# A change to a kernel

A Trainium2 kernel in raw Bass for eight cores. Each change is traced through the code before it is run; then its result is given, and at the end why.

## The inputs

From the reference program:

~~~python
D_MODEL = 1024
BATCH = 8
SEQ = 2048
DEPTH = 2
DEC_BATCH = 128
DEC_SEQ = 1
A_WIDTH = D_MODEL * 3 // 8
A_DK = 64
A_DV = 64
A_HEADS = A_WIDTH // A_DK
B_WIDTH = D_MODEL * 3 // 8
B_DV = 64
B_HEADS = B_WIDTH // B_DV
B_DK = B_DV // 2
B_QK = B_HEADS * B_DK
GLA_RANK = 16
GLA_TAU = 16.0
C_WIDTH = D_MODEL - A_WIDTH - B_WIDTH
C_GROUP = 16
C_GROUPS = C_WIDTH // C_GROUP
C_STATE = 64
MIX_WIDTH = A_WIDTH + B_WIDTH + C_WIDTH
CHUNK = 64
NORM_EPS = 1e-6
IN_SIZES = (A_WIDTH, A_WIDTH, A_WIDTH, A_WIDTH, B_QK, B_QK, B_WIDTH, B_WIDTH, GLA_RANK, C_WIDTH, C_WIDTH)
IN_TOTAL = sum(IN_SIZES)
def setup_inputs(seed: int = 0) -> dict:
    key = jax.random.key(seed)
    ks = jax.random.split(key, 32)
    f32 = jnp.float32
    def nrm(k, shape, scale):
        return jax.random.normal(k, shape, f32) * scale
    log_dt = jax.random.uniform(ks[20], (DEPTH, C_GROUPS), f32,
                                minval=math.log(1e-3), maxval=math.log(1e-1))
    a_im = math.pi * jnp.arange(C_STATE, dtype=f32)
    return {
        'x_prompt': nrm(ks[0], (BATCH, SEQ, D_MODEL), 1.0),
        'x_sample': nrm(ks[1], (DEC_BATCH, DEC_SEQ, D_MODEL), 1.0),
        'state_hgrn': nrm(ks[2], (DEPTH, DEC_BATCH, A_HEADS, A_DK, A_DV), 0.5),
        'state_gla': nrm(ks[3], (DEPTH, DEC_BATCH, B_HEADS, B_DK, B_DV), 1.0),
        'state_s5_re': nrm(ks[4], (DEPTH, DEC_BATCH, C_GROUPS, C_STATE), 0.5),
        'state_s5_im': nrm(ks[5], (DEPTH, DEC_BATCH, C_GROUPS, C_STATE), 0.5),
        'norm_g': 1.0 + nrm(ks[6], (DEPTH, D_MODEL), 0.02),
        'w_in': nrm(ks[7], (DEPTH, D_MODEL, IN_TOTAL), D_MODEL ** -0.5),
        'hg_lb_logits': nrm(ks[8], (DEPTH, A_WIDTH), 0.5),
        'hg_norm_g': 1.0 + nrm(ks[9], (DEPTH, A_WIDTH), 0.02),
        'gla_w2': nrm(ks[10], (DEPTH, GLA_RANK, B_QK), GLA_RANK ** -0.5),
        'gla_b2': nrm(ks[11], (DEPTH, B_QK), 0.01),
        'gla_norm_g': 1.0 + nrm(ks[12], (DEPTH, B_WIDTH), 0.02),
        's5_A_re': -0.5 + nrm(ks[13], (DEPTH, C_GROUPS, C_STATE), 0.01),
        's5_A_im': a_im + nrm(ks[14], (DEPTH, C_GROUPS, C_STATE), 0.01),
        's5_B_re': nrm(ks[15], (DEPTH, C_GROUPS, C_STATE, C_GROUP), (2 * C_GROUP) ** -0.5),
        's5_B_im': nrm(ks[16], (DEPTH, C_GROUPS, C_STATE, C_GROUP), (2 * C_GROUP) ** -0.5),
        's5_C_re': nrm(ks[17], (DEPTH, C_GROUPS, C_GROUP, C_STATE), C_STATE ** -0.5),
        's5_C_im': nrm(ks[18], (DEPTH, C_GROUPS, C_GROUP, C_STATE), C_STATE ** -0.5),
        's5_D': nrm(ks[19], (DEPTH, C_WIDTH), 1.0),
        's5_log_dt': log_dt,
        's5_w_glu': nrm(ks[21], (DEPTH, C_WIDTH, C_WIDTH), C_WIDTH ** -0.5),
        's5_b_glu': nrm(ks[22], (DEPTH, C_WIDTH), 0.01),
        'w_out': nrm(ks[23], (DEPTH, MIX_WIDTH, D_MODEL), MIX_WIDTH ** -0.5),
        'final_norm_g': 1.0 + nrm(ks[24], (D_MODEL,), 0.02),
    }
~~~

## The kernel

This version passes the check below. Parts that the changes do not touch are left out, as marked.

~~~python
import math
import numpy as np
import ml_dtypes
from contextlib import ExitStack
import concourse.bass as bass
import concourse.mybir as mybir
from concourse.bass_utils import run_bass_kernel_spmd
F32 = mybir.dt.float32
BF16 = mybir.dt.bfloat16
I32 = mybir.dt.int32
AF = mybir.ActivationFunctionType
ALU = mybir.AluOpType
AX = mybir.AxisListType
NCORES = 8
D = 1024
INT = 3216
EPS = 1e-6
NT = 16
NP = NT // 2
NL = 2
NMT = 5
BUBBLE = 1
C_G = (0, 96, 192, 304)
W_G = (96, 96, 112, 96)
C_FA, C_QA, C_ZC, C_UC, C_IA, C_VB, C_ZA, C_ZB = 400, 784, 1168, 1424, 1680, 2064, 2448, 2832
# ... lines 26 to 32 stand in the diff
for _n, _w in (("Are", 8), ("Aim", 8), ("ldt", 8), ("Br", 128), ("Bi", 128), ("Cr", 128), ("Ci", 128), ("lb0", 3), ("lb1", 3),
               ("gain", 6), ("b2", 2), ("bglu", 2), ("Dc", 2), ("D4", 8), ("lbh0", 64), ("lbh1", 64), ("b2bh", 32)):
    PAR[_n] = (_o, _w)
    _o += _w
NPAR = _o
NCB = 128 + 128 + 520 + 768
NCF = 65 + 9 + 2 + 3
LN_QS = math.log(32 ** -0.5)
TWO_PI = 2.0 * math.pi
def make_consts():
    p = np.arange(128)
    cb = np.zeros((128, NCB), np.float32)
    cb[:, 0:128] = np.eye(128)
    cb[:, 128:256] = p[:, None] <= p[None, :]
    cb[:, 256:776] = (np.arange(520) % 65 != 0)[None, :]
    cb[:, 776:1544] = (np.arange(768) % 128 != 0)[None, :]
    cf = np.zeros((128, NCF), np.float32)
# ... lines 50 to 94 left out
def build():
    nc = bass.Bass("TRN2", target_bir_lowering=False, dynamic_dma_scratch_size=8192)
    es = ExitStack()
    with es:
        NTOK = NT * 128
        NTOT = NT * NL
# ... lines 101 to 229 left out
            o, w = PAR[name]
            return PR[0:rows, o:o + w]
        act_p = Steps(s["act_p"], ["th", "dt", "lnc", "sin", "mag", "Bm0", "Bm1", "Bm2", "Bm3", "Tm0", "Tm1", "Tm2", "Tm3"])
        dve_p = Steps(s["dve_p"], ["dl", "c", "grid", "F", "pow", "Gp", "Tm"])
        pool_p = Steps(s["pool_p"], ["Cm%d" % j for j in range(6)])
        pe_p = Steps(s["pe_p"], ["Bm0", "Bm1", "Bm2", "Bm3", "Tm0", "Tm1", "Tm2", "Tm3"])
        act_s = Steps(s["act_s"], ["sq", "hT", "thn", "q", "v", "qkG", "rb", "z", "vb", "za", "zb", "zc", "uc", "eG", "yg", "th", "mT"])
        dve_s = Steps(s["dve_s"], ["xs", "hk", "gz", "gq", "R0", "R1", "x1", "x1b", "R2", "R3", "ys", "R4", "R5", "R6", "R7", "ms0", "R8", "R9",
                                   "R10", "R11", "ms1", "oc", "ob0", "ob1", "mix", "r0", "r1"])
        pool_s = Steps(s["pool_s"], ["rstd"] + [n + str(k) for k in range(12) for n in "SP"] + ["rs0", "rs1"])
        pe_s = Steps(s["pe_s"], ["xT", "FA", "QA", "IA", "G", "rb", "z", "VB", "ZA", "ZB", "ZC", "UC", "Bu", "y", "gl", "mT", "o0", "o1"])
        SST = [(0, k) for k in range(8)] + [(1, k) for k in range(4)]
        LAST = pos(NP * NL - 1) + 2
        TAIL = (NP, NP)
        def tensor_program(pe):
            own = Own(s["pe_own"])
# ... lines 246 to 252 stand in the diff
                    ri, half = n // 2, n % 2
                    pe.wait_ge(*freed["A%d" % (n % 2)])
                    for q in range(8):
                        i = pe.transpose(bf(A[n % 2])[:, q * 128:(q + 1) * 128],
                                         Gp[:, ri, q, 4 - 4 * half:8 - 4 * half, :].rearrange("p k e -> p (k e)"), ident)
                    i.then_inc(*pe_p.up("Bm%d" % n))
                    freed["A%d" % (n % 2)] = act_p.at("Bm%d" % n, l)
            def tables_T(l):
                pe.wait_ge(*pool_p.at("Cm5", l))
                for n in range(4):
                    pe.wait_ge(*freed["A%d" % (n % 2)])
                    for q in (2 * n, 2 * n + 1):
                        o = A[n % 2][:, (q % 2) * 256:(q % 2) * 256 + 256]
                        for ri in range(2):
                            pe.matmul(o[:, 128:256], lhsT=Gp[:, ri, q, 0:4, :].rearrange("p k e -> p (k e)"),
                                      rhs=Cm[:, ri, q, 1:5, :].rearrange("p k e -> p (k e)"), start=(ri == 0), stop=(ri == 1))
# ... lines 269 to 280 left out
            def x_transposes(T):
                a = BANK["x"]
                pe.wait_ge(s["xs"], T + 1)
                pe.wait_ge(*freed["A%d" % a])
                for k in range(8):
                    i = pe.transpose(bf(A[a])[:, k * 128:(k + 1) * 128], xs[:, k * 128:(k + 1) * 128], ident)
                i.then_inc(s["xT"], 1)
                freed["A%d" % a] = s["hT"], T + 1
            def feature(P, name, n, cols, ready, evac):
                a = BANK[name][n]
                weights_ready(P, ready)
# ... lines 292 to 294 left out
                    for k in range(8):
                        i = pe.matmul(A[a][0:w, b * 256:(b + 1) * 256], lhsT=win[:, k, c:c + w], rhs=hT[P % 2][:, k, :],
                                      start=(k == 0), stop=(k == 7))
                i.then_inc(s[name], 1)
                freed["A%d" % a] = s[evac], 2 * P + n + 1
            def blocks_G(P, part=(0, 1)):
                for n in part:
                    feature(P, "G", n, list(zip(C_G, W_G))[2 * n:2 * n + 2], 8, "GLe")
            def blocks_FA(P):
                feature(P, "FA", 0, [(C_FA, 128), (C_FA + 128, 128)], 8, "thn")
                feature(P, "FA", 1, [(C_FA + 256, 128)], 8, "thn")
            def blocks_QA(P):
                feature(P, "QA", 0, [(C_QA, 128), (C_QA + 128, 128)], 16, "qs")
                feature(P, "QA", 1, [(C_QA + 256, 128)], 16, "qs")
            def blocks_ZU(P):
                feature(P, "ZU", 0, [(C_ZC, 128), (C_ZC + 128, 128)], 16, "ZUe")
# ... lines 311 to 317 stand in the diff
                                  start=(k == 0), stop=(k == 7))
                i.then_inc(s["T%d" % n], 1)
                freed["A%d" % a] = s["T%de" % n], T + 1
            def lg(P):
                pe.wait_ge(s["GLe"], 2 * P + 2)
                pe.wait_ge(s["w2l"], 16 * (P // NP + 1))
                pe.wait_ge(*freed["M"])
                for b in range(2):
                    i = pe.matmul(M[0:96, b * 256:(b + 1) * 256], lhsT=w2s[96:112, b * 96:(b + 1) * 96], rhs=rbT[96:112, :],
                                  tile_position=(96, 0))
                i.then_inc(s["lg"], 1)
                freed["M"] = s["lgx"], P + 1
            def att_H(T):
                P, t = T // 2, slice(T % 2 * 128, T % 2 * 128 + 128)
                pe.wait_ge(s["Hk"], P + 1)
                pe.wait_ge(*freed["R0"])
# ... lines 334 to 432 left out
                    pe.matmul(o, lhsT=T4[:, q, 0, :], rhs=U4[:, r, kc, :, :].rearrange("p h n -> p (h n)"), start=True, stop=False)
                    pe.matmul(o[:, 64:128], lhsT=T4[:, q, 1, :], rhs=U4[:, r, kc, 0, :], start=False, stop=False)
                    for half in range(2):
                        for ri in range(2):
                            i = pe.matmul(o[:, half * 64:half * 64 + 64], lhsT=Cm[:, ri, q, 1 + 4 * half:5 + 4 * half, :].rearrange("p k e -> p (k e)"),
                                          rhs=X[:, ri, q, :], start=False, stop=(half == 1 and ri == 1))
                i.then_inc(s["yq"], 1)
                freed[b] = s["yg"], 2 * Q + kc + 1
            def s5_glu(Q, kc):
                pe.wait_ge(s["y4"], 256 * (Q + 1))
                pe.wait_ge(s["wgll"], 16 * (Q // 4 + 1))
                pe.wait_ge(*freed["S"])
                for k in range(2):
                    i = pe.matmul(S[:, :], lhsT=wgl[:, k, kc * 128:(kc + 1) * 128], rhs=yg[:, k, :], start=(k == 0), stop=(k == 1))
                i.then_inc(s["gl"], 1)
                freed["S"] = s["th"], 2 * Q + kc + 1
# ... lines 449 to 455 stand in the diff
                for k in range(8):
                    w = mixT[:, T % NMT, k, :] if k < 6 else oc[:, k - 6, (T % 4) * 128:(T % 4 + 1) * 128]
                    i = pe.matmul(OB(T, n), lhsT=w, rhs=wout[:, k, n * 512:(n + 1) * 512], start=(k == 0), stop=(k == 7))
                i.then_inc(s["o%d" % n], 1)
                freed[a] = s["r%d" % n], T + 1
            def sample_x(l):
                pe.wait_ge(*dve_s.at("xs", l))
                pe.wait_ge(*freed["A0"])
                for k in range(8):
                    i = pe.transpose(bf(A[0])[:, k * 16:(k + 1) * 16], sxb[:, k * 128:(k + 1) * 128], ident[0:16, 0:16])
                i.then_inc(*pe_s.up("xT"))
                freed["A0"] = act_s.at("hT", l)
            def sample_in(l):
                pe.wait_ge(*act_s.at("hT", l))
                def tok(a, c, n, name, after):
                    pe.wait_ge(*freed["A%d" % a])
# ... lines 472 to 475 left out
                tok(1, C_FA, 384, "FA", "thn")
# ... lines 477 to 542 left out
            for i in range(-2, LAST + 1):
                Pm2, Pm1, P0, P1, P2 = (pair_at(i + d) for d in (-2, -1, 0, 1, 2))
                Qi = P0 // 2 if P0 is not None and P0 % 2 else None
                Qo = Pm1 // 2 if Pm1 is not None and Pm1 % 2 else None
                Qg = Qo if i != NP else None
                G = [i - pos(NP * l) for l in range(NL)]
                if Qo is not None and Qo % 4 < 3:
                    s5_out(Qo, 0)
                    s5_out(Qo, 1)
                if P0 is not None:
                    blk_T(2 * P0, 0)
                    blk_T(2 * P0, 1)
                if Qi is not None:
                    s5_in(Qi, 0)
                if P0 is not None:
                    att_H(2 * P0)
                    k_transposes(2 * P0)
                    blk_T(2 * P0, 2)
                if P1 is not None:
                    blocks_G(P1, (0,))
                if P0 is not None:
                    att_G(2 * P0)
                    state(2 * P0)
                if Qi is not None:
                    s5_in(Qi, 1)
                if P1 is not None:
# ... lines 569 to 574 stand in the diff
                    out_H(2 * P0)
                    out_G(2 * P0)
                    att_H(2 * P0 + 1)
                    k_transposes(2 * P0 + 1)
                if P2 is not None and i != NP:
                    x_transposes(2 * P2)
                if P1 is not None:
                    blocks_FA(P1)
                if Qg is not None:
                    s5_glu(Qg, 0)
                if P0 is not None:
                    att_G(2 * P0 + 1)
                    for n in range(3):
                        blk_T(2 * P0 + 1, n)
                    state(2 * P0 + 1)
                if Qg is not None:
                    s5_glu(Qg, 1)
                for l in range(NL):
                    if G[l] == 4:
                        sample_s5(l)
                if P1 is not None:
                    blocks_QA(P1)
                if P1 is not None:
                    blocks_ZU(P1)
# ... lines 599 to 605 stand in the diff
                    out_H(2 * P0 + 1)
                    out_G(2 * P0 + 1)
                if P0 is not None and P0 % NP == NP - 1:
                    s5_out(P0 // 2, 0)
                    s5_out(P0 // 2, 1)
                for l in range(NL):
                    if G[l] == 2:
                        sample_x(l)
                    elif G[l] == 4:
                        sample_y(l)
                    elif G[l] == 6:
                        sample_glu(l)
                if Pm2 is not None:
                    for n in range(2):
# ... lines 620 to 632 stand in the diff
                    if G[l] == 0:
                        tables_B(l)
                        tables_T(l)
                if G[0] == TAIL[0]:
                    sample_out(0)
        def scalar_program(a):
            own = Own(s["act_own"])
            def act(out, in_, func, **kw):
                return a.activation(out=out, in_=in_, func=func, **kw)
            def silu_set():
                a.preload_act_table_set("silu_and_others")
            def lnexp_set():
                a.preload_act_table_set("natural_log_exp_and_others")
            def tables_lb(l):
                a.wait_ge(*dve_p.at("dl", l))
                act(hs[:, 0:3], hs[:, 0:3], AF.Tanh, scale=0.5)
                act(c1h[:, :], c1h[:, :], AF.Tanh, scale=0.5).then_inc(*act_p.up("th"))
                lnexp_set()
                act(pv(l, "ldt"), pv(l, "ldt"), AF.Exp).then_inc(*act_p.up("dt"))
                a.wait_ge(*dve_p.at("c", l))
                act(lnc[:, :], c1[:, :], AF.Ln).then_inc(*act_p.up("lnc"))
# ... lines 654 to 677 left out
            def square_x(T):
                a.wait_ge(s["ldx"], 16 * (T + 1))
                a.wait_ge(s["xT"], T)
                a.wait_ge(s["sqy"], max(0, T - T % 2 - NT - 8))
                act(xs[:, :], xin[:, :], AF.Square, accum_out=rs_x[:, 0:1]).then_inc(s["sqx"], 1)
            def move_hT(T):
                P, c = T // 2, T % 2
                a.wait_ge(s["xT"], T + 1)
                a.wait_ge(s["T2"], max(0, T - 3))
                act(hT[P % 2][:, :, c * 128:(c + 1) * 128], bf(A[BANK["x"]]).rearrange("p (k t) -> p k t", k=8), AF.Copy).then_inc(s["hT"], 1)
            def tanh_f(P, n):
                b = A[BANK["FA"][n]]
                a.wait_ge(s["FA"], 2 * P + n + 1)
# ... lines 691 to 710 left out
            def move_ZU(P, n):
                Q, h = P // 2, P % 2
                a.wait_ge(s["ZU"], 2 * P + n + 1)
                a.wait_ge(s["oc"], max(0, Q - 1))
                src = A[BANK["ZU"][n]][:, :].rearrange("p (b n s) -> p b s n", b=2, s=8)
# ... lines 716 to 719 left out
            def move_T(T, n):
# ... lines 721 to 723 left out
                if T == NT:
# ... lines 725 to 740 left out
            def move_mix(T):
                a.wait_ge(s["mxT"], T + 1)
                a.wait_ge(s["o1"], max(0, T - NMT + 1))
                if T in (4, NT):
                    a.wait_ge(*dve_p.at("Gp", T // NT))
                    a.wait_ge(*pool_p.at("Cm5", T // NT))
# ... lines 747 to 788 left out
            def tanh_glu(Q, kc):
                a.wait_ge(s["gl"], 2 * Q + kc + 1)
                a.wait_ge(s["oc"], Q)
                a.wait_ge(s["tg"], Q + kc)
                act(th, S[:, :], AF.Tanh, scale=0.5, bias=hbg[:, kc:kc + 1]).then_inc(s["th"], 1)
            def square_y(T, nx):
                a.wait_ge(s["r1"], T + 1)
                a.wait_ge(s["r0"], T + 1)
                a.wait_ge(s["fin"], max(0, T - NT - 1))
                a.wait_ge(s["xT"], nx)
                a.wait_ge(s["sqy"], T - NT)
# ... lines 800 to 806 left out
            def sample_in(l):
                a.wait_ge(*pe_s.at("FA", l))
# ... lines 809 to 850 left out
            def sample_sq2(l):
                a.wait_ge(*dve_s.at("r1", l))
                act(TT[0:16, 0:512].bitcast(BF16), sx, AF.Square, accum_out=ssm[0:16, 0:1]).then_inc(s["ssq2"], 1)
            a.wait_ge(s["ld_c"], 48)
            for i in range(-2, LAST + 1):
                Pm2, Pm1, P0, P1, P2 = (pair_at(i + d) for d in (-2, -1, 0, 1, 2))
                Qo = Pm1 // 2 if Pm1 is not None and Pm1 % 2 else None
                Qg = Qo if i != NP else None
                G = [i - pos(NP * l) for l in range(NL)]
                last = P0 is not None and P0 % NP == NP - 1
                if Qo is not None and Qo % 4 < 3:
                    a.preload_act_table_set("gelu_apprx_tanh_and_others")
                    gelu(Qo, 0)
                    gelu(Qo, 1)
                    for l in range(NL):
                        if G[l] == 6:
# ... lines 867 to 874 stand in the diff
                if P0 is not None:
                    move_k(2 * P0)
                    move_T(2 * P0, 2)
                if P2 is not None and i != NP:
                    square_x(2 * P2)
                if i == -2:
                    tables_lb(0)
                    silu_set()
                for l in range(NL):
                    if G[l] == 2:
                        sample_sq(l)
                if P1 is not None:
                    move_G(P1, 0)
# ... lines 888 to 893 stand in the diff
                    square_y(2 * (Pm2 - 1) + 1, NTOT)
                if P0 is not None:
                    square_o(2 * P0)
                    move_k(2 * P0 + 1)
                if P2 is not None and i != NP:
                    move_hT(2 * P2)
                if P1 is not None:
                    tanh_f(P1, 0)
                    tanh_f(P1, 1)
                if Qg is not None:
                    tanh_glu(Qg, 0)
                if P0 is not None:
                    for n in range(3):
                        move_T(2 * P0 + 1, n)
                if Qg is not None:
                    tanh_glu(Qg, 1)
                if G[1] == TAIL[1]:
                    sample_sq2(1)
                if P2 is not None and i != NP:
                    square_x(2 * P2 + 1)
                if P1 is not None:
                    silu_q(P1, 0)
                    silu_q(P1, 1)
                if P1 is not None:
                    move_ZU(P1, 0)
                    move_ZU(P1, 1)
                for l in range(NL):
                    if G[l] == 6:
                        sample_tanh(l)
                if i == -2:
                    move_hT(2 * P2 + 1)
                    tables_sin(0)
# ... lines 926 to 933 stand in the diff
                    gelu(P0 // 2, 0)
                    gelu(P0 // 2, 1)
                    move_mix(2 * P0)
                else:
                    lnexp_set()
                if P1 is not None:
# ... lines 940 to 952 stand in the diff
                for l in range(NL):
                    if G[l] == 2:
                        sample_hT(l)
                if P2 is not None and i not in (-2, NP):
                    move_hT(2 * P2 + 1)
                nx = NTOT if P2 is None else 2 * P2 + 2
                if Pm2 is not None and Pm2 >= NP and not last:
# ... lines 960 to 967 stand in the diff
                if Pm2 is not None and Pm2 >= NP and not last:
                    square_y(2 * Pm2 + 1, nx)
                for l in range(NL):
                    if G[l] == 2:
                        silu_set()
                        sample_in(l)
                    if G[l] == 0:
                        move_tables(l)
                if G[0] == TAIL[0]:
                    sample_mT(0)
        def vector_program(v):
            own = Own(s["dve_own"])
            def serial(i):
                i.then_inc(*own.up())
                v.wait_ge(*own.now())
            def mul(out, x, y):
# ... lines 984 to 1002 left out
            def tables_lb(l):
                v.wait_ge(s["ldp"], 16 * (l + 1))
                sub(hs[:, 0:3], pv(l, "lb1"), pv(l, "lb0"))
                sub(c1h[:, :], pv(l, "lbh1", 96), pv(l, "lbh0", 96))
                scale(nb2[:, :], pv(l, "b2", 96), -1.0)
                v.tensor_copy(out=b2h[:, :], in_=pv(l, "b2bh", 96))
                v.tensor_copy(out=gcol[:, :], in_=pv(l, "gain")).then_inc(*dve_p.up("dl"))
                v.wait_ge(*act_p.at("th", l))
                if l == 0:
                    v.memset(hs[:, 0:3], -1.0)
                    serial(v.memset(c1h[:, :], -1.0))
                affine(c0[:, :], hs[:, 0:3], 0.25, 0.75)
                affine(nc1[:, :], hs[:, 0:3], 0.25, -0.25)
                affine(c1[:, :], hs[:, 0:3], -0.25, 0.25)
                affine(c0h[:, :], c1h[:, :], 0.25, 0.75)
                affine(c1h[:, :], c1h[:, :], -0.25, 0.25).then_inc(*dve_p.up("c"))
# ... lines 1019 to 1040 left out
            def tables_F(l):
                s1, s2, sm = S1_, S2_, SM[l]
                v.wait_ge(*act_p.at("mag", l))
                e3, m3 = s2[:, 0:520].rearrange(q65, q=8), s1[:, 0:520].rearrange(q65, q=8)
                mul(ER[:, :, :], e3[:, :, 1:65], FR[:, :, 1:65])
                serial(stt(EI[:, :, :], e3[:, :, 1:65], -1.0, FI[:, :, 1:65], ALU.mult, ALU.mult))
                mul(FR[:, :, :], FR[:, :, :], m3)
                mul(FI[:, :, :], FI[:, :, :], m3).then_inc(*dve_p.up("F"))
                Pr, Pi, mg = sm[:, 96:168], sm[:, 168:240], s2[:, 592:664]
                mul(Pr, Pr, mg)
                serial(mul(Pi, Pi, mg))
                scale(sm[:, 240:312], Pr, -1.0)
                scale(sm[:, 312:384], Pi, -1.0).then_inc(*dve_p.up("pow"))
                v.wait_ge(*dve_p.at("pow", l))
                Pr3, Pi3 = Pr.rearrange(k8, k=9), Pi.rearrange(k8, k=9)
                v.tensor_copy(out=a1[:, 0, :], in_=Pr3[:, 1, :])
                v.tensor_copy(out=a1[:, 1, :], in_=Pi3[:, 1, :])
# ... lines 1058 to 1118 left out
            def scale_win(l, c):
                v.wait_ge(s["win%d" % c], 32 * (l + 1))
                for k in range(8):
                    w_ = win[:, k, CHUNKS[c][0]:CHUNKS[c][1]]
                    scale(w_, w_, ng[:, l * 8 + k:l * 8 + k + 1]).then_inc(s["wsc"], 1)
            def scale_wout(l):
                v.wait_ge(s["wout"], 32 * (l + 1))
                for k in range(6):
                    scale2(wout[:, k, :], wout[:, k, :], gcol[:, k:k + 1], 8.0).then_inc(s["wsc"], 1)
            def scans(P):
                l3 = lf[:, :].rearrange("p (j t) -> p j t", j=6)
                g3 = lgp[:, :].rearrange("p (j t) -> p j t", j=4)
                v.wait_ge(s["lf"], P + 1)
                serial(v.tensor_reduce(out=hs[:, :], in_=l3[:, :, 0:64], axis=AX.X, op=ALU.add))
                serial(sub(l3[:, :, 0], l3[:, :, 0], hs[:, :]))
                v.tensor_tensor_scan(out=lf[:, :], data0=hmask, data1=lf[:, :], initial=0.0, op0=ALU.mult, op1=ALU.add).then_inc(s["Hb"], 1)
                v.wait_ge(s["lgp"], P + 1)
                serial(v.tensor_reduce(out=gs[:, :], in_=g3[:, :, 0:64], axis=AX.X, op=ALU.add))
                serial(sub(g3[:, :, 0], g3[:, :, 0], gs[:, :]))
                v.tensor_tensor_scan(out=lgp[:, :], data0=hmask[0:96, 0:512], data1=lgp[:, :], initial=0.0, op0=ALU.mult, op1=ALU.add).then_inc(s["Gb"], 1)
# ... lines 1139 to 1156 left out
            def state_in(T):
                d, c = dd[T // 2 % 2], T % 2
                if T % NT == 0:
# ... lines 1160 to 1257 left out
            def final(T):
                v.wait_ge(s["rsy"], T - NT + 1)
# ... lines 1260 to 1329 left out
            v.memset(attG[64:128, :, :, 0:64], 0.0).then_inc(s["init"], 1)
            v.wait_ge(s["ld_c"], 48)
            v.wait_ge(s["init"], 2)
            for i in range(-2, LAST + 1):
                Pm2, Pm1, P0, P1 = (pair_at(i + d) for d in (-2, -1, 0, 1))
                Qi = P0 // 2 if P0 is not None and P0 % 2 else None
                Qo = Pm1 // 2 if Pm1 is not None and Pm1 % 2 else None
                Qg = Qo if i != NP else None
                G = [i - pos(NP * l) for l in range(NL)]
                last = P0 is not None and P0 % NP == NP - 1
                if i == -2:
                    tables_lb(0)
                    tables_bias(0)
                    tables_EF(0)
                    scale_win(0, 0)
                    tables_F(0)
# ... lines 1346 to 1364 stand in the diff
                    final(2 * (Pm2 - 1))
                if P0 is not None:
                    qk_tilde(P0)
                    state_decay(P0)
                    state_in(2 * P0)
                Pm3 = pair_at(i - 3)
                if P0 is None and Pm3 is not None and Pm3 >= NP:
                    final(2 * Pm3 + 1)
                for l in range(NL):
                    if G[l] == 1:
                        tables_D(l)
                    elif G[l] == 5:
                        sample_read(l, 5)
                    elif G[l] == 7:
                        sample_read(l, 11)
                if P0 is not None:
# ... lines 1381 to 1435 left out
                if last:
                    if P0 < NP:
                        scale_win(1, 0)
                    reduce_o(2 * P0 + 1)
                if Pm2 is not None:
                    residual(2 * Pm2)
                for l in range(NL):
                    if G[l] == 4:
                        sample_read(l, 3)
                    elif G[l] == 6:
                        sample_read(l, 9)
                if P1 is not None and i != NP:
                    scans(P1)
                for l in range(NL):
                    if G[l] == 4:
                        sample_ys(l)
# ... lines 1452 to 1458 stand in the diff
                    if G[l] == 4:
                        sample_read(l, 4)
                    elif G[l] == 6:
                        sample_read(l, 10)
                if P0 is not None and not last:
                    reduce_o(2 * P0 + 1)
                if G[1] == TAIL[1]:
                    sample_final()
                if Pm2 is not None and Pm2 >= NP and not last:
                    final(2 * Pm2)
                for l in range(NL):
                    if G[l] == 3:
# ... lines 1471 to 1478 stand in the diff
        def gpsimd_program(p):
            own = Own(s["pool_own"])
            def serial(i):
                i.then_inc(*own.up())
                p.wait_ge(*own.now())
            def power(out, x, n):
                r, c = x.shape
# ... lines 1486 to 1492 stand in the diff
                for h in range(2):
                    p.dma_start(out=win[:, 4 * h:4 * h + 4, c0_:c1_], in_=w_in[l, :, 4 * h:4 * h + 4, c0_:c1_]).then_inc(s["win%d" % c], 16)
            def weights_out(l):
                p.wait_ge(s["o1"], NT * l)
                if l:
                    p.wait_ge(*pe_s.at("o1", l - 1))
                for h in range(2):
                    p.dma_start(out=wout[:, 4 * h:4 * h + 4, :], in_=w_out[l, :, 4 * h:4 * h + 4, :]).then_inc(s["wout"], 16)
            def weights_gate(l):
                p.wait_ge(s["lg"], NP * l)
                if l:
                    p.wait_ge(*pe_s.at("z", l - 1))
                p.dma_start(out=w2s[96:112, :], in_=w2[l, :, :]).then_inc(s["w2l"], 16)
            def weights_glu(l):
                p.wait_ge(s["gl"], 8 * l)
                if l:
                    p.wait_ge(*pe_s.at("gl", l - 1))
                p.dma_start(out=wgl[:, :, :].rearrange("p k e -> p (k e)"), in_=wglu[l, :, :]).then_inc(s["wgll"], 16)
            def tables_C(l, k0, ri):
                k8, k16 = "p (k q) -> p k q", "p (k q c) -> p k q c"
                p.wait_ge(*dve_p.at("pow", l))
                p.wait_ge(s["yq"], 8 * l)
                sm = SM[l]
                Pr3, Pi3 = sm[:, 96:168].rearrange(k8, k=9), sm[:, 168:240].rearrange(k8, k=9)
                nr3, ni3 = sm[:, 240:312].rearrange(k8, k=9), sm[:, 312:384].rearrange(k8, k=9)
                Cr, Ci = (pv(l, n).rearrange("p (q c) -> p q c", q=8) for n in ("Cr", "Ci"))
                a_, b_ = (t.rearrange(k16, k=3, q=8) for t in PT)
                sh = [128, 3, 8, 16]
                Pa, Xa, Pb, Xb = ((Pr3, Cr, ni3, Ci), (nr3, Ci, ni3, Cr))[ri]
                p.tensor_tensor(out=a_, in0=Pa[:, k0:k0 + 3, :].unsqueeze(3).broadcast_to(sh), in1=Xa.unsqueeze(1).broadcast_to(sh), op=ALU.mult)
                serial(p.tensor_tensor(out=b_, in0=Pb[:, k0:k0 + 3, :].unsqueeze(3).broadcast_to(sh), in1=Xb.unsqueeze(1).broadcast_to(sh),
                                       op=ALU.mult))
                for h in range(2):
                    p_ = slice(64 * h, 64 * h + 64)
                    i = p.tensor_tensor(out=Cm[p_, ri, :, k0:k0 + 3, 16 * h:16 * h + 16].rearrange("p q k c -> p k q c"), in0=a_[p_], in1=b_[p_], op=ALU.add)
                i.then_inc(*pool_p.up("Cm%d" % (k0 // 3 * 2 + ri)))
                p.wait_ge(*pool_p.at("Cm%d" % (k0 // 3 * 2 + ri), l))
# ... lines 1530 to 1550 left out
            def scale_x(T):
                p.wait_ge(s["sqx"], T + 1)
                serial(power(rs_x[:, 1:2], rs_x[:, 0:1], D))
                p.tensor_scalar(out=xs[:, :], in0=xin[:, :], scalar1=rs_x[:, 1:2], scalar2=D ** 0.5, op0=ALU.mult,
                                op1=ALU.mult).then_inc(s["xs"], 1)
# ... lines 1556 to 1559 left out
            def rstd_y(T):
                p.wait_ge(s["sqy"], T - NT + 1)
# ... lines 1562 to 1564 left out
            weights_gate(0)
            weights_glu(0)
            for c in range(2):
                weights_in(0, c)
            p.memset(Gp[:, :, :, :, :].rearrange("p r q k e -> p (r q k e)"), 0.0).then_inc(s["Gz"], 1)
            p.wait_ge(s["init"], 1)
            for i in range(-2, LAST + 1):
                Pm2, P0, P2 = (pair_at(i + d) for d in (-2, 0, 2))
                if i == NP - 1:
                    weights_gate(1)
                    weights_in(1, 0)
                    weights_in(1, 1)
                if i == NP + 2:
                    weights_glu(1)
                    weights_out(1)
                G = [i - pos(NP * l) for l in range(NL)]
                for l in range(NL):
# ... lines 1582 to 1592 stand in the diff
                        power(ssm[0:16, 2:3], ssm[0:16, 0:1], D).then_inc(*pool_s.up("rstd"))
                    elif G[l] == 7:
                        for m in range(2):
                            p.wait_ge(*dve_s.at("ms%d" % m, l))
                            power(ssm[0:96, 5 + m:6 + m], ssm[0:96, 3 + m:4 + m], 64).then_inc(*pool_s.up("rs%d" % m))
                    elif G[l] in (4, 6):
# ... lines 1599 to 1616 stand in the diff
                    if G[l] in (4, 6):
                        sample_state(l, 3 * G[l] - 8)
                        sample_state(l, 3 * G[l] - 7)
                if i == -1:
                    for k0 in (0, 3, 6):
                        for ri in range(2):
                            tables_C(0, k0, ri)
                if i == NP + 1:
                    tables_C(1, 6, 0)
                    tables_C(1, 6, 1)
                if i == NP:
                    p.wait_ge(s["ss_y"], 16)
                    p.memset(Gp[:, :, :, :, :].rearrange("p r q k e -> p (r q k e)"), 0.0).then_inc(s["Gz"], 1)
                last = P0 is not None and P0 % NP == NP - 1
                if G[1] == TAIL[1]:
                    rstd_y(2 * (Pm2 - 1))
                    rstd_y(2 * (Pm2 - 1) + 1)
# ... lines 1634 to 1642 left out
        def sync_program(sp):
# ... lines 1644 to 1647 left out
            def x_load(T):
                l = T // NT
                sp.wait_ge(s["xs"], T)
                if l:
                    sp.wait_ge(s["sty%d" % (T % 2)], 16 * ((T - NT) // 2 + 1))
                sp.dma_start(out=xin[:, :], in_=(y0 if l else xp)[(T % NT) * 128:(T % NT + 1) * 128, :]).then_inc(s["ldx"], 16)
            def r_load(T):
                l = T // NT
                if T < NTOT - 2:
                    sp.wait_ge(s["sty%d" % (T % 2)], 16 * (T // 2))
                else:
                    sp.wait_ge(s["xs"], NTOT)
                    sp.wait_ge(s["T2"], NTOT - 2)
                sp.dma_start(out=XR(T), in_=(y0 if l else xp)[(T % NT) * 128:(T % NT + 1) * 128, :]).then_inc(s[LDR(T)[0]], 16)
            def y_store(T):
                if T >= NT:
                    sp.wait_ge(s["fin"], T - NT + 1)
# ... lines 1665 to 1669 left out
                sp.dma_start(out=dst[(T % NT) * 128:(T % NT + 1) * 128, :], in_=XR(T)).then_inc(s["sty%d" % (T % 2)], 16)
# ... lines 1671 to 1718 left out
                sp.dma_start(out=so_[:, m * 384:(m + 1) * 384], in_=scr_o[m].rearrange("(b h) v -> b (h v)", h=6)).then_inc(s["ldo"], 16)
            sp.dma_start(out=cb[:, :], in_=cb_d[:, :]).then_inc(s["ld_c"], 16)
            sp.dma_start(out=cf[:, :], in_=cf_d[:, :]).then_inc(s["ld_c"], 16)
            sp.dma_start(out=ng[:, :], in_=normg[:, :]).then_inc(s["ld_c"], 16)
            params(0)
            for i in range(-2, LAST + 1):
                Pm2, Pm1, P0, P1, P2 = (pair_at(i + d) for d in (-2, -1, 0, 1, 2))
                G = [i - pos(NP * l) for l in range(NL)]
                if P2 is not None:
                    x_load(2 * P2)
                if i == NP - 1:
                    params(1)
                for l in range(NL):
                    if G[l] == TAIL[l]:
                        sp.wait_ge(s["X"], 4 * l + 4)
                        head_in(l, 0)
                        head_in(l, 1)
# ... lines 1736 to 1741 stand in the diff
                Pm3 = pair_at(i - 3)
                if Pm3 is not None:
                    y_store(2 * Pm3)
                if Pm2 is not None and Pm2 < NP * NL - 1:
                    r_load(2 * Pm2)
                for l in range(NL):
# ... lines 1748 to 1754 stand in the diff
                if Pm2 is not None and Pm2 < NP * NL - 1:
                    r_load(2 * Pm2 + 1)
                for l in range(NL):
                    if G[l] in (4, 6):
                        for k in range(3 * G[l] - 11, 3 * G[l] - 9):
                            state_store(l, k)
                            state_load(l, k + 3)
                if P1 is not None and P1 % 2:
                    u_out(P1 // 2)
                for l in range(NL):
                    if G[l] == 1:
                        sp.wait_ge(s["X"], 4 * l + 1)
                        if l:
                            sp.wait_ge(s["ss_y"], 16)
                        sp.dma_start(out=sx_in, in_=(y0s if l else xsm)[:, :]).then_inc(s["ld_xs"], 16)
                    elif G[l] == 2:
# ... lines 1771 to 1819 left out
def kernel_impl(inp):
# ... lines 1821 to 1870 left out
    y_prompt = np.stack([R[c]["yp"] for c in range(NCORES)], 0).reshape(8, NT * 128, D)
# ... lines 1872 to 1882 left out
~~~

## The check

Each version is built for the chip and then run in the instruction-level simulator with its race detector on. The run must end, and the outputs must be finite and agree with the reference within bounds. A version can fail by a data race, a semaphore race, a deadlock, NaN or inf, wrong values, a read of memory that it has not written, or a refusal by the build. The simulator fills memory that was never written with NaN and refuses most reads of bytes that still belong to an earlier tile.

## Change 1, to the kernel above

~~~diff
--- before.py
+++ after.py
@@ -26,7 +26,7 @@
 COLS = np.concatenate([np.arange(a, b) for a, b in (
     (1536, 1632), (1728, 1824), (1632, 1728), (2688, 2704), (1824, 1920), (384, 768), (0, 384), (2960, 3216),
     (2704, 2960), (768, 1152), (1920, 2304), (1152, 1536), (2304, 2688))])
-CHUNKS = ((0, 784), (784, 1680), (1680, 3216))
+CHUNKS = ((0, 784), (784, 1680), (1680, 2192), (2192, 2704), (2704, 3216))
 BANK = {"T": (0, 1, 0), "G": (1, 0), "FA": (0, 1), "QA": (1, 0), "ZU": (1, 0), "o": (0, 1), "x": 1}
 PAR = {}
 _o = 0
@@ -246,7 +246,7 @@
             freed = {k: (s["Wc"], 0) for k in ("A0", "A1", "M", "S", "R0", "R1", "O")}
             def weights_ready(P, n):
                 if P % NP == 0:
-                    pe.wait_ge(s["wsc"], 30 * (P // NP) + n)
+                    pe.wait_ge(s["wsc"], 46 * (P // NP) + n)
             def tables_B(l):
                 pe.wait_ge(*dve_p.at("Gp", l))
                 for n in range(4):
@@ -311,7 +311,7 @@
                 feature(P, "ZU", 1, [(C_UC, 128), (C_UC + 128, 128)], 16, "ZUe")
             def blk_T(T, n):
                 P, c, a = T // 2, T % 2, BANK["T"][n]
-                weights_ready(P, 24)
+                weights_ready(P, 24 + 8 * n)
                 pe.wait_ge(*freed["A%d" % a])
                 for k in range(8):
                     i = pe.matmul(A[a][:, :], lhsT=hT[P % 2][:, k, c * 128:(c + 1) * 128], rhs=win[:, k, C_IA + 512 * n:C_IA + 512 * n + 512],
@@ -449,7 +449,7 @@
             def out_proj(T, n):
                 a = "A%d" % BANK["o"][n] if T % 2 else "R%d" % n
                 if n == 0:
-                    weights_ready(T // 2, 30)
+                    weights_ready(T // 2, 46)
                     pe.wait_ge(s["mxe"], T + 1)
                     pe.wait_ge(s["oc"], T // 4 + 1)
                 pe.wait_ge(*freed[a])
@@ -569,6 +569,8 @@
                     blocks_G(P1, (1,))
                 if Pm1 is not None:
                     mix_transposes(2 * Pm1 + 1)
+                if i == NP:
+                    x_transposes(2 * P2)
                 if G[1] == TAIL[1]:
                     sample_out(1)
                 if P0 is not None:
@@ -599,7 +601,6 @@
                 if P1 is not None:
                     lg(P1)
                 if i == NP:
-                    x_transposes(2 * P2)
                     s5_glu(Qo, 0)
                     s5_glu(Qo, 1)
                 if P0 is not None:
@@ -620,13 +621,11 @@
                         out_proj(2 * Pm2, n)
                 if P0 is not None:
                     mix_transposes(2 * P0)
-                if P2 is not None and i != NP:
+                if P2 is not None:
                     x_transposes(2 * P2 + 1)
                 if Pm2 is not None:
                     for n in range(2):
                         out_proj(2 * Pm2 + 1, n)
-                if i == NP:
-                    x_transposes(2 * P2 + 1)
                 for l in range(NL):
                     if G[l] == 2:
                         sample_in(l)
@@ -867,8 +866,7 @@
                             sample_gelu(l)
                 silu_set()
                 if i == NP:
-                    tables_lb(1)
-                    silu_set()
+                    square_x(2 * P2)
                 if P0 is not None:
                     move_T(2 * P0, 0)
                     move_T(2 * P0, 1)
@@ -888,6 +886,10 @@
                     move_G(P1, 1)
                 if Pm1 is not None:
                     move_mix(2 * Pm1 + 1)
+                if i == NP:
+                    move_hT(2 * P2)
+                    tables_lb(1)
+                    silu_set()
                 if G[1] == TAIL[1]:
                     sample_mT(1)
                     square_y(2 * (Pm2 - 1), NTOT)
@@ -926,8 +928,10 @@
                     lnexp_set()
                     tables_mag(0)
                 if i == NP:
+                    tanh_glu(Qo, 0)
                     tables_sin(1)
-                    square_x(2 * P2)
+                    tanh_glu(Qo, 1)
+                    square_x(2 * P2 + 1)
                 if last:
                     square_o(2 * P0 + 1)
                     a.preload_act_table_set("gelu_apprx_tanh_and_others")
@@ -940,13 +944,8 @@
                     log_f(P1)
                     log_g(P1)
                 if i == NP:
-                    move_hT(2 * P2)
-                    silu_set()
-                    tanh_glu(Qo, 0)
-                    tanh_glu(Qo, 1)
-                    square_x(2 * P2 + 1)
-                    lnexp_set()
                     tables_mag(1)
+                    move_hT(2 * P2 + 1)
                 if P0 is not None and not last:
                     move_mix(2 * P0)
                     square_o(2 * P0 + 1)
@@ -960,8 +959,6 @@
                     square_y(2 * Pm2, nx)
                 if P1 is not None:
                     exps(P1)
-                if i == NP:
-                    move_hT(2 * P2 + 1)
                 for l in range(NL):
                     if G[l] == 4:
                         sample_eG(l)
@@ -1346,19 +1343,23 @@
                     scale_win(0, 1)
                     tables_B(0)
                 if i == -1:
-                    scale_win(0, 2)
-                if i == NP:
-                    tables_lb(1)
+                    for c in (2, 3, 4):
+                        scale_win(0, c)
                 if Pm1 is not None and P0 is None:
                     mix(2 * Pm1 + 1)
                 if i == NP:
+                    scale_win(1, 1)
+                    tables_lb(1)
+                if i == NP:
                     tables_EF(1)
                     sample_mix(0)
-                    scans(P1)
+                    for c in (2, 3, 4):
+                        scale_win(1, c)
                     s5_gate(Qo, 0)
                     s5_gate(Qo, 1)
                     tables_bias(1)
-                    scale_win(1, 2)
+                    scans(P1)
+                    tables_F(1)
                 if G[1] == TAIL[1]:
                     sample_mix(1)
                     sample_res(1)
@@ -1452,7 +1453,6 @@
                 if Pm2 is not None:
                     residual(2 * Pm2 + 1)
                 if i == NP:
-                    tables_F(1)
                     tables_B(1)
                     sample_res(0)
                 for l in range(NL):
@@ -1471,8 +1471,6 @@
                         sample_keys(l)
                 if i == 0:
                     scale_wout(0)
-                if i == NP - 1:
-                    scale_win(1, 1)
                 if i == NP + 2:
                     scale_wout(1)
             final(NTOT - 1)
@@ -1486,7 +1484,7 @@
                 serial(p.tensor_scalar(out=x, in0=x, scalar1=n * EPS, scalar2=None, op0=ALU.add))
                 return p.tensor_tensor(out=out, in0=x, in1=mhalf[0:r, 0:c], op=ALU.pow)
             def weights_in(l, c):
-                p.wait_ge(s[("FA", "ZU", "T2")[c]], NT * l)
+                p.wait_ge(s[("FA", "ZU", "T0", "T1", "T2")[c]], NT * l)
                 if l:
                     p.wait_ge(*pe_s.at("UC", l - 1))
                 c0_, c1_ = CHUNKS[c]
@@ -1582,11 +1580,11 @@
                     if G[l] in (4, 6):
                         sample_state(l, 3 * G[l] - 12)
                         sample_state(l, 3 * G[l] - 11)
+                if P2 is not None:
+                    scale_x(2 * P2)
                 if i == NP + 1:
                     tables_C(1, 0, 0)
                     tables_C(1, 0, 1)
-                if P2 is not None:
-                    scale_x(2 * P2)
                 for l in range(NL):
                     if G[l] == 2:
                         p.wait_ge(*act_s.at("sq", l))
@@ -1599,18 +1597,21 @@
                         sample_state(l, 3 * G[l] - 10)
                 if i == NP + 1:
                     tables_C(1, 3, 0)
-                    tables_C(1, 3, 1)
                 if P0 is not None:
                     rstd_o(2 * P0)
+                if i == NP + 1:
+                    tables_C(1, 3, 1)
                 for l in range(NL):
                     if G[l] in (4, 6):
                         sample_state(l, 3 * G[l] - 9)
                 if P2 is not None:
                     scale_x(2 * P2 + 1)
                 if i == NP - 1:
-                    weights_in(1, 2)
+                    for c in (2, 3, 4):
+                        weights_in(1, c)
                 if i == -2:
-                    weights_in(0, 2)
+                    for c in (2, 3, 4):
+                        weights_in(0, c)
                 if i == -1:
                     weights_out(0)
                 for l in range(NL):
@@ -1736,6 +1737,8 @@
                         sp.dma_start(out=sx, in_=(y0s if l else xsm)[:, :]).then_inc(s["ld_xs"], 16)
                 if Pm1 is not None and Pm1 % 2:
                     y_back(Pm1 // 2)
+                if i == NP:
+                    x_load(2 * P2 + 1)
                 if Pm2 == NP * NL - 2:
                     r_load(NTOT - 2)
                     r_load(NTOT - 1)
@@ -1748,7 +1751,7 @@
                     if G[l] in (4, 6):
                         state_store(l, 3 * G[l] - 12)
                         state_load(l, 3 * G[l] - 9)
-                if P2 is not None:
+                if P2 is not None and i != NP:
                     x_load(2 * P2 + 1)
                 if Pm3 is not None:
                     y_store(2 * Pm3 + 1)
~~~

### Trace

1. The hunks, in order.
- `CHUNKS`: the last column range becomes three of 512 columns; this reaches `win`, `win2` to `win4`.
- `weights_ready`: base 30 becomes 46. `blk_T` waits 24 + 8n; `out_proj` waits 46.
- PE at i == NP: `x_transposes(2*P2)` moves before `blocks_FA`, and `x_transposes(2*P2+1)` moves before the odd `out_proj` (bank A1, `xT`).
- Scalar at NP: `square_x`, `move_hT`, `tables_lb(1)`, `tanh_glu`, `tables_mag(1)` are reordered.
- Vector: `scale_win(1,1)` moves from NP-1 to NP. `mix` now precedes `tables_lb(1)`, `scans` follows the gates, and `tables_F(1)` moves earlier.
- GpSimd: `weights_in` waits on FA, ZU, T0, T1, T2. `tables_C` moves behind `scale_x` and `rstd_o`.
- Sync: `x_load(2*P2+1)` moves forward at NP.

2. Indices. NP = 8 and BUBBLE = 1. The uses of `pos` and `pair_at`, whose definitions are left out, fit one empty position at i = 8. There Pm2 = 6, Pm1 = 7, P0 = None, P1 = 8, P2 = 9 and Qo = 3. The moved tiles are then 18 and 19.

3. Do the columns match the matmuls? C_IA = 1680, so n = 0, 1, 2 reads 1680:2192, 2192:2704 and 2704:3216, exactly chunks 2, 3 and 4. Layer 0 raises `wsc` to 8, 16, 24, 32, 40, then `scale_wout` makes it 46. The `blk_T` thresholds 24, 32 and 40 are the completions of those chunks. Layer 1 gives 54, 62, 70, 78, 86, 92, and `out_proj(16)` asks 46 + 46 = 92. Only Vector is seen raising `wsc`. The counts close.

4. Can a reload overwrite weights still being read? Chunks 2, 3 and 4 wait for T0, T1, T2 >= 16, which follow `blk_T(15, n)`. The Trainium skill's TensorE page states that matmuls complete in program order, so each count covers its chunk's reads. The sample reads are covered by `pe_s.at("UC", l - 1)`. Each chunk still has two DMAs of +16, and `scale_win` waits for 32 or 64, the full count.

5. Do `win3` and `win4` exist? The creation of `s` lies in left-out lines 101 to 229. If names are listed there rather than derived from `CHUNKS`, the build stops. The printed lines do not decide; this remains a risk.

6. Tile 18. `square_x(18)` waits ldx >= 304 and xT >= 18. The load waits xs >= 18 and sty0 >= 32, the stores of tiles 0 and 2, long issued. `square_x` uses `xs` as a dump, but xT >= 18 means tile 17 has been transposed. `scale_x(18)` waits sqx >= 19; no new wait precedes it on GpSimd at i = 8.
PE reaches `x_transposes(18)` after `blocks_G(8)` and `mix_transposes(15)`. A1 was last taken by G n=0, so the wait is GLe >= 17, from `move_G(8,0)`, which stands ahead of `move_hT(18)` on Scalar. Then FA n=1 waits hT >= 19 on A1. The bank hand-over holds.

7. Does `move_hT(18)` overwrite an `hT` half in use? It writes `hT[1]`, columns 0:128, last read by `blk_T(14, 2)`. Its wait is T2 >= 15, exactly that tile. Tile 19 waits T2 >= 16, tile 15. Both halves close.

8. Is there a cycle among Scalar, Vector and PE around `tables_lb(1)`? Scalar now runs `move_mix(15)` before it, so PE needs `mix(15)`. Vector calls `mix(2 * Pm1 + 1)` ahead of `tables_lb(1)`, which waits for Scalar's `th`. With the old Vector order there would be a cycle; the hunk moves both together. `scale_win(1,1)` needs only DMAs issued at i = 7, and PE needs its 62 only at QA. No cycle.
`move_G(8)` now runs before the layer 1 bounds exist. Its body is left out; the printed gate-bias and bound writers feed separate names (`nb2`, `c0`, `c1`), and nothing printed shows `move_G` reading them.

9. Tile 19. `x_load(19)` waits xs >= 19, from `scale_x(18)`, which needs none of the later sync work (`y_store(10)`, `r_load(12)`). `square_x(19)` waits xT >= 19 before writing `xs`, and that also covers the `rs_x` reuse. `x_transposes(19)` waits A1's ZUe from `move_ZU(8,0)`, earlier on Scalar. It stands after `out_proj(12)`, which asks oc >= 12//4 + 1 = 4. `oc` reaches 4 through `s5_gate(3,1)`, ahead of `tables_F(1)` on Vector. `out_proj(13,1)` then waits hT >= 20 on A1. This closes.

10. `tanh_glu(3,1)` waits tg >= 4, so its predecessor must be consumed by `s5_gate(3,0)`. Vector reaches that gate after `tables_EF(1)`, `sample_mix(0)` and three `scale_win` calls. Could `tables_EF` wait on `tables_sin(1)`, now behind `tanh_glu(3,0)`? Even so, `tanh_glu(3,0)` needs only gl >= 7, oc >= 3 and tg >= 3; PE gets to `s5_glu(3,0)` through FA, QA, ZU and `lg`, whose evacuations precede on Scalar and whose weights are chunks 0 and 1. No loop forms.
`tables_bias(1)` remains behind `s5_gate(3,1)`, so `hbg` is not visibly changed under `tanh_glu`. The tanh calls now fall before the switch to the exp/log set.

11. Does `th` share bytes with the grid that `tables_sin` reads? `th` is a bare access pattern, and its allocation is left out. The old order also had `th` live between the table stages, but after the sine, so an alias on a sine input is not excluded by printed lines. No printed line shows one.

12. `tables_F(1)` waits for `mag`. Scalar reaches `tables_mag(1)` after `log_f(8)` and `log_g(8)`, before `move_hT(19)`. `log_g(8)` needs `lg(8)`, earlier on PE than `out_proj(12)`. `scans(8)` on Vector waits `lf` and `lgp` >= 9, both before `mag`. The residuals of 12 and 13 now run after F, but nothing up to `mag` waits for them. Whether residuals touch ER or FR is in left-out lines; `tables_B(1)` still follows F in order.

13. GpSimd at i = 9: `tables_C(1,3,1)` now follows `rstd_o(16)`, which needs `square_o(16)`. Scalar issues that before `move_mix(16)`, the one that waits Cm5. `scale_x(21)` needs `square_x(21)`, also earlier than `move_mix(16)`. PE's `tables_T(1)` stands at the end of i = 9. No cycle.

14. Weighing. No certain fault follows from the printed lines. The riskiest new access is `x_transposes(18)` into A1 between G and FA, closed by `freed["A%d" % a] = s["hT"], T + 1` and GLe >= 17. The remaining doubts are the unseen creation of `win3`/`win4` and unseen aliases of `th` and the table scratch. The forecast is a pass.

Verdict before the run: it passes the check (chance of passing: 75 in 100).

### Result

The version passed the check.

## Why change 1 passed

A near version deadlocked:

~~~text
DeadlockException: Deadlock detected!
simulate(): machine quiescent with 5 timeline(s) still parked — deadlock:
  Core 0: PE waits for DVE, DVE waits for PE.
  Core 0: PE is stuck at I-6315 (EventSemaphore, just before kernel.py:317): wsc (Sem209) is 24 and must be >= 32. DVE I-3949 (TensorScalarPtr, kernel.py:989) would add 1, but comes 83 instructions after I-3866, where DVE is stuck; 51 more instructions would add to it.
  Core 0: DVE is stuck at I-3866 (EventSemaphore, just before kernel.py:981): Hat (Sem214) is 0 and must be >= 1. PE I-6333 (Matmult, kernel.py:337) would add 1, but comes 18 instructions after I-6315, where PE is stuck; 31 more instructions would add to it.
[cut]
~~~

From that version to this one:

~~~diff
--- before.py
+++ after.py
@@ -1344,5 +1344,6 @@
                     tables_B(0)
                 if i == -1:
-                    scale_win(0, 2)
+                    for c in (2, 3, 4):
+                        scale_win(0, c)
                 if Pm1 is not None and P0 is None:
                     mix(2 * Pm1 + 1)
@@ -1610,5 +1611,6 @@
                         weights_in(1, c)
                 if i == -2:
-                    weights_in(0, 2)
+                    for c in (2, 3, 4):
+                        weights_in(0, c)
                 if i == -1:
                     weights_out(0)
~~~

The easiest place to break was the layer 0 side of splitting one column chunk into three. `blk_T` now waits `weights_ready(P, 24 + 8 * n)`, that is 24, 32 and 40 on `wsc`, so in the first pair chunks 2 and 3 must be loaded and scaled before PE can reach `att_H(0)`, and chunk 4 before the `blk_T(0, 2)` that follows it.

The two loops `for c in (2, 3, 4):` around `weights_in(0, c)` at i == -2 and `scale_win(0, c)` at i == -1 do this. They raise `wsc` from 16 to 24, 32 and 40.

The near version kept `weights_in(0, 2)` and `scale_win(0, 2)` alone. Its message fits: `wsc` is 24 and must be >= 32, with PE parked just before the matmul of `blk_T`. Vector was parked on `Hat` >= 1, an increment that PE would make 18 instructions later. The next increment of `wsc` that Vector would make lay 83 instructions behind its own wait, in `scale_wout(0)`: the message leaves 1 + 51 = 52 increments, which is 6 for `scale_wout(0)`, 40 for the layer 1 chunks and 6 for `scale_wout(1)`. Each engine waited for the other.

With the loops present, 40 is reached before Vector enters i = 0, where that wait on `Hat` likely stands; `scale_wout(0)` then gives 46, the base and the `out_proj` threshold. The rule comes from the code's counts; the message confirms it.

The trace in hindsight. The forecast was right. Step 3 decided it: 8, 16, 24, 32, 40, 46 for layer 0 and 54 to 92 for layer 1 recount correctly against 24 + 8n and base 46.

One clause of step 10 does not fit `lg`: its weights are `w2s`, loaded by `weights_gate(1)`, not chunks 0 and 1, and `log_g(8)`, which needs `lg(8)`, stands after `tanh_glu(3,0)` on Scalar. The conclusion stands, since `s5_glu(3,0)` waits for S and not for M. Step 5 rested on the left-out creation of `s`; the pass settles that `win3` and `win4` exist. Steps 8, 10, 11 and 12 rested partly on left-out bodies of `move_G`, `tables_EF`, the allocation of `th` and the residuals. The pass closes those doubts for the simulator only; no chip run is shown.

To carry over. When one weight chunk is split and a consumer's semaphore threshold grows per piece, count the load and the scaling of every piece for each layer separately, and check that they precede the first wait that could block the scaling engine on the consumer.
